# A change to a kernel

A Trainium2 kernel in raw Bass. Each change is traced through the code before it is run; then its result is given, and at the end why.

## The inputs

From the reference program:

~~~python
D_MODEL = 1024
BATCH = 1
SEQ = 256
DEPTH = 1
D_MIX = 1024
HG_HEADS = 4
HG_KDIM = 128
HG_VDIM = 128
HG_WIDTH = HG_HEADS * HG_VDIM
HG_CHUNK = 64
SW_HEADS = 4
SW_HDIM = 64
SW_WIDTH = SW_HEADS * SW_HDIM
SW_PATTERNS = ((128, 1), (512, 4), (2048, 16))
SW_BLOCK = 128
RK_HEADS = 4
RK_HDIM = 64
RK_WIDTH = RK_HEADS * RK_HDIM
RK_DECAY_LORA = 64
RK_AAA_LORA = 64
RK_MV_LORA = 32
RK_GATE_LORA = 128
RK_GN_EPS = 64e-5
HG_IN = 4 * HG_WIDTH
SW_IN = 3 * SW_WIDTH
RK_IN = 3 * RK_WIDTH + RK_DECAY_LORA + RK_AAA_LORA + RK_GATE_LORA
N_IN = HG_IN + SW_IN + RK_IN
D_FF = 2816
CONV_W = 3
PLE_DIM = 256
NORM_EPS = 1e-6
MEM_LEN = 256
EPS = 1e-6
NEG_INF = -1e30
CONV_WIDTH = 512
CONV_KERNEL = 31
NSA_HEADS = 8
HEAD_DIM = 64
NSA_WIDTH = NSA_HEADS * HEAD_DIM
NSA_KV_GROUPS = 2
HEADS_PER_GROUP = NSA_HEADS // NSA_KV_GROUPS
KV_WIDTH = NSA_KV_GROUPS * HEAD_DIM
MIX_WIDTH = CONV_WIDTH + NSA_WIDTH
ROT_DIM = HEAD_DIM // 4
ROPE_THETA = 500000.0
CMP_BLOCK = 32
CMP_STRIDE = 16
def setup_inputs(seed=0):
    out = dict(first_inputs(seed))
    for name, value in second_inputs(seed + 1).items():
        if name != "x":
            out[name + "_2"] = value
    return out
def setup_inputs(seed=0):
    import zlib
    import numpy as np
    out = dict(_drawn_inputs(seed))
    spreads = {}
    factors = {'norm_mix_g': 3.71,
     'norm_ffn_g': 4.109,
     'norm_ple_g': 8.0,
     'final_norm_g': 2.787,
     'hgrn_gnorm_g': 7.196,
     'rwkv_w2': 8.0,
     'rwkv_a0': 4.623,
     'rwkv_a2': 5.119,
     'rwkv_k_k': 6.656,
     'rwkv_k_a': 4.307,
     'rwkv_ln_w': 8.0,
     'rwkv_ln_b': 8.0,
     'ffn_conv_b': 4.439,
     'mix_norm_g_2': 5.917,
     'conv_dw_b_2': 3.35,
     'conv_ln_g_2': 6.249,
     'conv_ln_b_2': 7.512,
     'cmp_pos_2': 8.0,
     'cmp_b1_2': 8.0,
     'cmp_b2_2': 8.0,
     'mem_q_norm_g_2': 8.0,
     'mem_kv_norm_g_2': 8.0,
     'peer_norm_g_2': 8.0,
     'peer_w_q_2': 4.173,
     'peer_sub_keys_2': 4.145,
     'peer_u_2': 4.582,
     'peer_v_2': 4.157,
     'final_norm_g_2': 2.823}
    for name, (base, spread) in spreads.items():
        noise = np.random.default_rng([zlib.crc32(name.encode()), seed]).standard_normal(out[name].shape)
        drawn = base * np.exp(spread * noise) if base else spread * noise
        out[name] = jnp.asarray(drawn.astype(out[name].dtype))
    for name, factor in factors.items():
        out[name] = (out[name] * factor).astype(out[name].dtype)
    return out
~~~

## The kernel

This version passes the check below. Parts that the changes do not touch are left out, as marked.

~~~python
import concourse.bass as bass
import numpy as np
from concourse import mybir
from contextlib import ExitStack
F32 = mybir.dt.float32
F32R = mybir.dt.float32r
I32 = mybir.dt.int32
U32 = mybir.dt.uint32
ALU = mybir.AluOpType
ACT = mybir.ActivationFunctionType
AX = mybir.AxisListType
P = 128
T = 256
TT = T // P
D = 1024
KD = D // P
CW = 512
UNIT = 1024
UNITS = 4
EPS = 1e-6
NEG = -1e30
HG_H, HG_K, HG_C = 4, 128, 64
RK_H, RK_N, RK_C = 4, 64, 128
# ... lines 24 to 29 left out
CONV_K, CONV_T = 31, 4
CONV_PE = 20
NSA_H, NSA_G, NSA_D = 8, 2, 64
# ... lines 33 to 42 left out
EARLY = EARLY_SELECT + EARLY_GATES
# ... lines 44 to 48 left out
                "drhrdrdrdhdhrddddhrhrddddhddddrdrdddhrrrrhddrddhdrhrhhrhrdhddddddrddddhddddddddrddddddddrrdddddrdddd"
                "ddddddddddddrhm")
MEMORY_ORDER = ("ddddddddddddddddddaaddabbdddaabddabdddbaddbdaddaabeebbbedffeddddfddeddfddddddfedddfeeffddeeffddddddd"
# ... lines 52 to 58 stand in the diff
STREAM = {}
_at = 0
for _name, _count in (("w_in feature", 5), ("w_in token", 3), ("mem_k", 2), ("mem_v", 2), ("w_out", 2), ("ffn_up", 11), ("ple_proj, ffn_down", 6),
                      ("ple_gate", 2), ("w_in_2 token", 3), ("w_in_2 feature", 2), ("w_out_2", 2), ("mem_q", 2), ("mem_o", 2), ("peer_q", 4), ("peer early u", EARLY // 4),
                      ("peer early v", EARLY // 4), ("peer", (P - EARLY) // 2 + 1)):
    STREAM[_name] = (_at, _count)
    _at += _count
N_CHUNKS = _at
def columns_plan():
    plan, at = {}, 0
    for name, n in (("norm_mix_g", 8), ("norm_ffn_g", 8), ("norm_ple_g", 8), ("rwkv_mu", 8), ("rwkv_w0", 2),
                    ("rwkv_a0", 2), ("rwkv_k_k", 2), ("rwkv_k_a", 2), ("rwkv_r_k", 2),
# ... lines 71 to 77 stand in the diff
COLS, N_COLS = columns_plan()
ROWS_1 = {"hgrn_gnorm_g": (0, 512), "rwkv_ln_w": (512, 256), "rwkv_ln_b": (768, 256)}
def shape_constants():
    i = np.arange(P)
    token = np.arange(T)
    always = [np.eye(P), np.broadcast_to(i, (P, P))]
    first = []
    def from_left_to_right(b):
        left, right = i % b < b // 2, i % b >= b // 2
# ... lines 87 to 104 left out
    second = [rows(np.where(k <= q, 0.0, NEG)), rows(seen * 1.0), rows(np.where(seen, 0.0, NEG))]
# ... lines 106 to 110 left out
class Lane:
    def __init__(self, sem, chained):
        self.sem, self.chained, self.n, self.steps, self.known = sem, chained, 0, [], {}
        self.strand, self.last = "main", {"main": 0}
    def now(self):
        return (self.sem, self.last[self.strand])
    def wait(self, *needs):
        for need in needs:
            if need is None or need[1] <= 0:
                continue
            sem, value = need
            if self.known.get(id(sem), 0) < value:
                self.known[id(sem)] = value
                self.steps.append(lambda e, sem=sem, value=value: e.wait_ge(sem, value))
    def do(self, f, *needs, own=None):
        self.wait(*needs)
        if self.chained if own is None else own:
            self.wait(self.now())
        self.n += 1
        self.last[self.strand] = self.n
        self.steps.append(lambda e: f(e).then_inc(self.sem, 1))
        return self.now()
    def quiet(self, f, *needs):
        self.wait(*needs)
        self.steps.append(f)
# ... lines 136 to 140 left out
        self.pairs, self.free, self.strand = pairs, [()] * (2 * len(pairs)), "main"
        self.turn = {"main": 0}
        self.range = {"main": (4, 4)}
    def take(self, n=1):
        lo, count = self.range[self.strand]
        turn = self.turn[self.strand]
        if n == 2 and turn % 2:
            turn += 1
        at = lo + turn % count
        self.turn[self.strand] = turn + n
        needs = [x for b in range(at, at + n) for x in self.free[b]]
        return at, self.pairs[at // 2][:, at % 2 * 512:(at % 2 + n) * 512], needs
    def release(self, at, n, *tokens):
        for b in range(at, at + n):
            self.free[b] = tokens
def build(nc, stream, cols, rows, consts0, consts1, consts2, x, mem, positions, small_w, cmp_w1, cmp_w2, peer_keys, p_t, out):
    ctx = ExitStack()
    with ctx:
        def sb(name, shape, dt=F32):
            return ctx.enter_context(nc.sbuf_tensor(name, shape, dt))
        def sem(name):
            return ctx.enter_context(nc.semaphore(name))
# ... lines 163 to 168 left out
        xn = sb("xn", [P, TT, D])
        col = sb("col", [P, N_COLS])
        row = sb("row", [P, D])
        ident_iota = sb("ident_iota", [P, 2 * P])
        picks = sb("picks", [P, 3, T])
        ss = sb("ss", [P, 40])
        ident, iota = ident_iota[:, 0:P], ident_iota[:, P:2 * P]
        ps_chunk = [ctx.enter_context(nc.psum_tensor(f"ps_chunk{i}", [P, 1024], F32)) for i in range(2)]
        ps_misc = ctx.enter_context(nc.psum_tensor("ps_misc", [P, 4, 512], F32))
        misc = ps_misc[:, :, :].rearrange("p b n -> p (b n)")
        banks = Banks([ps_chunk[0][:, :], ps_chunk[1][:, :], misc[:, 0:1024], misc[:, 1024:2048]])
        s_w = [sem(f"s_w{i}") for i in range(UNITS)]
        s_hi1, s_hi = sem("s_hi1"), sem("s_hi")
        s_lo1, s_lo = sem("s_lo1"), sem("s_lo")
        s_use1, s_use = sem("s_use1"), sem("s_use")
        s_ev = sem("s_ev")
        s_out = sem("s_out")
        pe = Lane(sem("s_pe"), False)
        dve = Lane(sem("s_dve"), True)
# ... lines 188 to 191 left out
        def c(name, i=0, n=1):
            return col[:, COLS[name][0] + i:COLS[name][0] + i + n]
# ... lines 194 to 198 left out
        def phase(name, *tensors):
            memory_of.close()
            for key, shape, dt in tensors:
                places[key] = memory_of.enter_context(nc.sbuf_tensor(f"{name}_{key}", shape, dt))
# ... lines 203 to 216 left out
        chunk_at = [0]
# ... lines 218 to 268 left out
        through = []
# ... lines 270 to 298 left out
            def run(e):
                n, end = first, first + count
                while n < end and (n == first or n % 2):
                    body(e, n % 2, n, n // 2)
                    n += 1
                pairs = (end - n) // 2
                if pairs > 1:
                    with e.Fori(0, pairs) as i:
                        for slot in range(2):
                            body(e, slot, i * 2 + (n + slot), i + n // 2)
                    n += 2 * pairs
                while n < end:
                    body(e, n % 2, n, n // 2)
                    n += 1
            lane.steps.append(run)
        widths = {STREAM["w_in token"][0] + 2: RK_H * RK_N, STREAM["w_in_2 token"][0] + 1: 280}
        def split_hi(e, q, n, width=CW):
            e.wait_ge(s_w[q], n * 16 + 16)
            for part, used_up, made in ((0, s_use1, s_hi1), (1, s_use, s_hi)):
                if not isinstance(n, int) or UNITS * n + q >= 2:
                    e.wait_ge(used_up, n * UNITS + (q - 1))
                s = slice(part * CW, part * CW + width)
                e.activation(w_hi[q % 2][:, s], raw[q][:, s], ACT.Copy).then_inc(made, 1)
        def split_lo(e, q, n, parts=(0, 1), width=CW):
            for part, high, made in [((0, s_hi1, s_lo1), (1, s_hi, s_lo))[i] for i in parts]:
                e.wait_ge(high, n * UNITS + (q + 1))
                s = slice(part * CW, part * CW + width)
                e.tensor_tensor(w_lo[q % 2][:, s], raw[q][:, s], w_hi[q % 2][:, s].bitcast(F32),
                                ALU.subtract).then_inc(made, 1)
        halves_of_unit = ((0, s_lo1, s_use1), (1, s_lo, s_use))
        split_ahead = [1]
        def split_chunks(first, count, act_hooks=(), dve_hooks=(), more=0, ahead=2):
            begin = split_ahead[0]
            split_ahead[0] = ahead
            for lane, split, hooks in ((act, split_hi, act_hooks), (dve, split_lo, dve_hooks)):
# ... lines 334 to 344 left out
                def run(e, body=body, split=split, hooks=hooks):
                    body(e, first, 0, False, begin)
                    n, end = first + 1, first + count + min(more, 1)
                    pairs = (end - n) // 2
# ... lines 349 to 368 left out
                lane.wait((s_ev, first))
# ... lines 370 to 386 left out
                                skip_group_check=True)
            return last
        def room(e, n):
# ... lines 390 to 396 stand in the diff
            def first_two(e, slot, n):
                units = [(ps_chunk[slot][:, q * T:(q + 1) * T], (w_hi[q], w_lo[q])) for q in range(2)]
                for k in range(KD):
                    e.wait_ge(*by_k[k][0])
                    for q, (o, w) in enumerate(units):
# ... lines 402 to 404 left out
                for o, w in units:
                    for part, _, used_up in halves_of_unit:
                        low_x(e, o, w, range(4 * part, 4 * part + 4), by_k).then_inc(used_up, 1)
            def last_unit(e, slot, n):
                q = UNITS - 1
                w = (w_hi[q % 2], w_lo[q % 2])
                for t in range(TT):
                    for part, made, used_up in halves_of_unit:
# ... lines 413 to 415 left out
                        last = product3(e, ps_chunk[slot][:, t * CW:(t + 1) * CW],
                                        [x[:, k, t * P:(t + 1) * P] for x in (x_hi, x_lo)],
                                        [a[:, part * CW:(part + 1) * CW] for a in w], False, k == KD - 1)
                        if t == TT - 1:
# ... lines 420 to 425 stand in the diff
                for q in range(UNITS):
                    if fresh and not token_major and q < 2:
                        if q == 0:
                            first_two(e, slot, n)
# ... lines 430 to 434 left out
                    for part, made, used_up in halves_of_unit:
                        e.wait_ge(made, n * UNITS + (q + 1))
                        if token_major:
                            k = 2 * q + part
                            if fresh:
                                e.wait_ge(*by_k[k][0])
# ... lines 441 to 445 left out
                        else:
                            for k in range(4 * part, 4 * part + 4):
                                last = product3(e, ps_chunk[slot][:, q * T:(q + 1) * T],
                                                [a[:, k * P:(k + 1) * P] for a in w],
                                                [x[:, k, :] for x in (x_hi, x_lo)], k == 0, k == KD - 1)
# ... lines 451 to 457 stand in the diff
                return
            split_up_to[0] += 1
            width = widths.get(u // UNITS, CW)
            act.quiet(lambda e: split_hi(e, u % UNITS, u // UNITS, width))
            pool.quiet(lambda e: split_lo(e, u % UNITS, u // UNITS, (0,), width))
            if second:
                dve.quiet(lambda e: split_lo(e, u % UNITS, u // UNITS, (1,), width))
        def woven_products(u, n, q, part, some, token_major, ps, left, x_made=None, tile_end=False):
            width = widths.get(n, CW)
            w = (w_hi[u % 2], w_lo[u % 2])
            _, made, used_up = halves_of_unit[part]
            def run(e):
                e.wait_ge(made, u + 1)
                if token_major:
                    if q == 0 and part == 0 and n:
                        e.wait_ge(*left[some])
# ... lines 474 to 480 left out
                else:
                    if q % 2 == 0 and part == 0 and some == 0 and n:
                        e.wait_ge(*left[q // 2])
# ... lines 484 to 489 left out
                elif tile_end:
                    last.then_inc(s_tile, 1)
            pe.quiet(run)
        def woven_first_two(u, ps, left, by_k, i):
            units = [(ps[:, q * T:(q + 1) * T], (w_hi[q], w_lo[q])) for q in range(2)]
            def high(e):
                if i == 0 and u:
                    e.wait_ge(*left)
                for k in (2 * i, 2 * i + 1):
                    e.wait_ge(*by_k[k][0])
# ... lines 500 to 503 left out
            def low(e):
                o, w = units[i // 2 - 2]
                part = i % 2
                low_x(e, o, w, range(4 * part, 4 * part + 4), by_k).then_inc(halves_of_unit[part][2], 1)
            pe.quiet(high if i < 4 else low)
        def dense(first, count, token_major, evac, *needs, by_k=(), pairs=1, func=lambda n: ACT.Copy, midway=None,
                  scale=None):
            def left_by(n):
                return ((s_ev, n - 1),) * 2 if pairs == 2 else ((s_eva, dense_number[n - 1]) if n - 1 in dense_number else (s_ev, n), (s_ev, n))
            def products(u, part, some):
                n, q = divmod(u, UNITS)
                woven_products(u, n, q, part, some, token_major, ps_chunk[n % pairs], left_by(n),
                               by_k if token_major and n == first else None)
            def evacuate(u):
# ... lines 518 to 529 stand in the diff
            for n in range(first, first + count):
                dense_number[n] = len(dense_number) + 1
            units = range(first * UNITS, (first + count) * UNITS)
            if by_k and not token_major:
                woven_split(units[0])
                woven_split(units[1])
                for i in range(8):
                    woven_first_two(units[0], ps_chunk[first % pairs], left_by(first)[0], by_k, i)
                    if i == 4:
                        woven_split(units[2])
                    yield
# ... lines 541 to 546 stand in the diff
                        products(u, part, some)
                        if (part, some) == (0, 0):
                            woven_split(u + 1)
# ... lines 550 to 554 left out
        def dense_again(first, end):
            split_up_to[0], dense_end[0] = UNITS * first + split_ahead[0], UNITS * end + 1
            split_ahead[0] = 1
            pool.wait((s_lo1, split_up_to[0]))
        def evacuated(n, *lanes):
# ... lines 560 to 562 left out
            for lane in lanes:
                lane.wait((s_ev, n))
        def half_evacuated(n, *lanes):
# ... lines 566 to 568 left out
            for lane in lanes:
                lane.wait((s_eva, dense_number[n - 1]))
        def copy_hook(first, dst):
            def hook(e, slot, m):
                e.wait_ge(s_use, m * UNITS + UNITS)
                at = m - first
                e.activation(dst(at) if isinstance(at, int) else dst(bass.ds(at, 1)), ps_chunk[slot][:, :],
                             ACT.Copy).then_inc(s_ev, 1)
# ... lines 577 to 579 left out
        PART, BIAS, ROOT, INV = 0, 4, 6, 8
        diagonal = picks[:, 0, :].rearrange("p (t n) -> p t n", t=TT)
        s_part, s_sum = sem("s_part"), sem("s_sum_h")
# ... lines 583 to 586 left out
        def prepare_root():
            act.quiet(lambda e: e.activation(ss[:, 15:16], c("one"), ACT.Sqrt))
        def inverse_root(squared, bias, *needs, scale=1.0 / D):
            made = []
            for t in range(TT):
                root = act.do(lambda e, t=t: e.activation(ss[:, ROOT + t:ROOT + t + 1], ss[:, 2 + t:3 + t], ACT.Sqrt,
                                                          scale=scale, bias=bias(t)), squared[t](), *needs, own=False)
                dve.do(lambda e, t=t: e.reciprocal(ss[:, INV + t:INV + t + 1], ss[:, ROOT + t:ROOT + t + 1]), root)
                made.append(dve.do(lambda e, t=t: e.tensor_scalar(diagonal[:, t, :], ident, ss[:, INV + t:INV + t + 1],
                                                                  None, ALU.mult)))
            return made
        def keep_warm(n):
            at, ps, free = banks.take()
            pe.wait(*free)
            for _ in range(n):
                pe.quiet(mm(ps[:, 0:P], ident, ident))
            banks.release(at, 1)
        half_bias = lambda t: ss[:, BIAS + t:BIAS + t + 1]
        def scaled_x(src, gain, diagonals):
            taken = [banks.take() for _ in range(KD // 2)]
            place = lambda k: (2 * (k // 4) + k % 2, k // 2 % 2)
            turned = [None] * KD
            for k0 in (0, 4):
                for t in range(TT):
                    for k in (k0, k0 + 2, k0 + 1, k0 + 3):
                        b, i = place(k)
                        _, ps, free = taken[b]
                        turned[b] = pe.do(mm(ps[:, (2 * i + t) * P:(2 * i + t + 1) * P], src[:, t, k * P:(k + 1) * P],
                                             diagonal[:, t, :]), diagonals[t], *free)
            by_k = []
            for k in range(KD):
                b, i = place(k)
                by_k += into_x(taken[b][1][:, i * T:(i + 1) * T], k, gain, [turned[b]] + [by_k[k - 2][1] for _ in range(i)])
                if i:
                    banks.release(taken[b][0], 1, by_k[k][1])
            return by_k
        class HalfOfX:
# ... lines 624 to 629 left out
            def place(self, k):
                b, i = (k - self.k0) % 2, (k - self.k0) // 2
                return b, self.taken[b][1][:, i * T:(i + 1) * T]
            def tiles(self):
                return [self.k0 + i for i in range(4)]
            def turn(self, *ready):
                for t in range(TT):
                    for k in (self.k0, self.k0 + 2, self.k0 + 1, self.k0 + 3):
                        b, o = self.place(k)
# ... lines 639 to 644 stand in the diff
                    self.high[k] = act.do(lambda e, k=k, o=o: e.activation(x_hi[:, k, :], o, ACT.Copy, scale=self.gain(k)),
                                          self.turned[b], own=False)
            def lows(self, *some):
                for k in some or self.tiles():
                    b, o = self.place(k)
                    self.low[k] = dve.do(lambda e, k=k, o=o: e.scalar_tensor_tensor(
                        out=x_lo[:, k, :], in0=o, scalar=self.gain(k), in1=x_hi[:, k, :].bitcast(F32),
                        op0=ALU.mult, op1=ALU.subtract), self.high[self.k0 + 2 + b], own=False)
                    if k >= self.k0 + 2:
                        banks.release(self.taken[b][0], 1, self.low[k])
        class BothHalves:
            def __init__(self, *halves):
                self.halves = list(halves)
            def __getitem__(self, k):
                half = self.halves[k // 4]
                return half.high[k], half.low[k]
        def squares_of_tile(t, at, *needs, scratch=None):
            return act.do(lambda e: e.activation(xn[:, t, :] if scratch is None else scratch, h[:, t, :], ACT.Square,
                                                 accum_out=ss[:, at + t:at + t + 1]), *needs, own=False)
        def turn(srcs, needs, evac, rows_out=P, banks_n=1):
            at, ps, free = banks.take(banks_n)
            for i, s in enumerate(srcs):
                done = pe.do(lambda e, i=i, s=s: e.transpose(ps[0:rows_out, i * P:(i + 1) * P], s, ident),
                             *needs, *free)
            tokens = evac(ps[0:rows_out, 0:len(srcs) * P], done)
            banks.release(at, banks_n, *tokens)
            return tokens
# ... lines 672 to 678 left out
        def feature_major(src, gain, needs, k0=0, tiles=KD):
            by_k = []
            for b in range(tiles // 2):
                pieces = [src[:, t, k * P:(k + 1) * P] for k in (2 * b, 2 * b + 1) for t in range(TT)]
                def evac(ps, done, b=b):
                    by_k.extend(into_x(ps, k0 + 2 * b, gain, [done]))
                    return (by_k[-1][1],)
# ... lines 686 to 688 left out
            def evac(ps, done):
                if lane is act:
                    return (act.do(lambda e: e.activation(dst, ps, ACT.Copy), done),)
                return (dve.do(lambda e: e.tensor_copy(dst, ps), done),)
# ... lines 693 to 732 left out
        def add_projection(name, by_k=()):
# ... lines 734 to 751 left out
            def first_squares(e, slot, m):
                if m == first:
                    e.wait_ge(s_ev, first + 1)
                    for t in range(TT):
                        e.activation(xn[:, t, 0:CW], h[:, t, 0:CW], ACT.Square,
                                     accum_out=ss[:, PART + t:PART + t + 1]).then_inc(s_part, 1)
# ... lines 758 to 760 left out
        def woven_projection(name, order, x_parts, needs):
# ... lines 762 to 767 left out
            def first_half(e):
                e.wait_ge(s_use, first * UNITS + end_0)
                e.tensor_tensor(h[:, :, 0:CW], h[:, :, 0:CW],
                                ps_chunk[first % 2][:, :].rearrange("p (t n) -> p t n", t=TT), ALU.add).then_inc(s_ev, 1)
            def first_squares(e):
                e.wait_ge(s_ev, first + 1)
                for t in range(TT):
                    e.activation(xn[:, t, 0:CW], h[:, t, 0:CW], ACT.Square,
                                 accum_out=ss[:, PART + t:PART + t + 1]).then_inc(s_part, 1)
            def second_half(e):
                e.wait_ge(s_part, parts + TT)
                e.tensor_scalar(ss[:, BIAS:BIAS + TT], ss[:, PART:PART + TT], 1.0 / D, EPS, ALU.mult, ALU.add)
                for t in range(TT):
                    e.wait_ge(*((s_tile, tile), (s_use, first * UNITS + 2 * UNITS))[t])
# ... lines 782 to 784 left out
                e.sem_inc(s_ev, 1)
# ... lines 786 to 814 left out
        def part_of_x(src, first_q, count, t, x_parts):
            def evac(ps, done):
                hi, lo = (a[:, 2 * first_q:2 * (first_q + count), t * P:(t + 1) * P] for a in (x_hi, x_lo))
                ps = ps.rearrange("p (k n) -> p k n", n=P)
                a = act.do(lambda e: e.activation(hi, ps, ACT.Copy), done, own=False)
                return (dve.do(lambda e: e.tensor_tensor(lo, ps, hi.bitcast(F32), ALU.subtract), a, own=False),)
# ... lines 821 to 823 left out
        def split_second():
            if split_ahead[0] == 1:
                dve.wait((s_lo1, UNITS * chunk_at[0] + 1))
# ... lines 827 to 832 stand in the diff
            diagonals = inverse_root(squared, half_bias, *bias_made)
            split_second()
            return scaled_x(h, gain, diagonals)
# ... lines 836 to 850 left out
        squared = [lambda t=t: square(t, slice(0, D), 2 + t, have_x[t]) for t in range(TT)]
        diagonals = inverse_root(squared, lambda t: c("eps"))
# ... lines 853 to 858 left out
        turned = scaled_x(h, lambda k: c("norm_mix_g", k), diagonals)
# ... lines 860 to 1016 left out
        def rwkv():
# ... lines 1018 to 1021 left out
            U, RH = picks[:, 2, :], cut(T)
# ... lines 1023 to 1283 left out
        kv = nc.dram_tensor("memory_kv", [4, P, UNIT], F32, kind="Internal").ap()
# ... lines 1285 to 1326 left out
        weave(MIXERS_ORDER, dense=(0, 2, dense_chunks()), rwkv=(4, 4, rwkv_to_x()), hgrn=(2, 2, hgrn_and_windows()),
              memory=(0, 2, memory_tokens()))
# ... lines 1329 to 1334 left out
        added = added_by["w_out"]
# ... lines 1336 to 1408 left out
        def ffn_down(GT_hi, GT_lo, s_gl, first, count, into_p):
# ... lines 1410 to 1428 left out
            pe.wait((s_ev, first))
            pe.steps.append(down)
            act.wait((s_use, UNITS * first + 2))
# ... lines 1432 to 1435 left out
            def half_sum(t, half):
                cols = slice(half * CW, (half + 1) * CW)
                return dve.do(lambda e: e.tensor_tensor(h[:, t, cols], h[:, t, cols], ps_chunk[t][:, cols], ALU.add),
                              own=False)
            dve.wait((s_use1, UNITS * (first + count)))
            half_sums = [half_sum(t, 0) for t in range(TT)]
            squared = [square(t, slice(0, CW), PART + t, half_sums[t]) for t in range(TT)]
            dve.wait((s_use, UNITS * (first + count)))
            half_sums = [half_sum(t, 1) for t in range(TT)]
            dve.quiet(lambda e: e.sem_inc(s_ev, count), half_sums[-1])
# ... lines 1446 to 1450 left out
        added = ffn(added)
        def ple_and_norm(added):
            ple = places["ple"].rearrange("p (t n) -> p t n", t=TT)
# ... lines 1454 to 1460 stand in the diff
                at = m - first
                if at == 0:
# ... lines 1463 to 1494 stand in the diff
                    cols = halves[0]
                    for src, made, at, over in ((h, s_ple_sum, PART, gate), (xn, s_gain, 10, ple)):
                        for t in range(TT):
# ... lines 1498 to 1533 stand in the diff
            k2 = cut(consts2.shape[1])
            pos_raw = cut(TT)
            arena_free = (dve.now(), act.now())
            causal = k2[:, 0:512].rearrange("p (t n) -> p t n", t=TT)
            seen = k2[:, 512:544].rearrange("p (t n) -> p t n", t=TT)
            seen_add = k2[:, 544:576].rearrange("p (t n) -> p t n", t=TT)
            inv = k2[:, 576:584]
# ... lines 1541 to 1550 stand in the diff
                have_2 = load("second", pos_raw.bitcast(I32), positions)
                load("cmp", cmpw1.rearrange("p a b c -> p (a b c)"), cmp_w1)
# ... lines 1553 to 1565 stand in the diff
            U = cut(CONV_T, T + pad)
            Y = cut(CONV_T, T)
            half, side = CONV_PE // 2, P // 2
            block = [slice(0, side), slice(side, P)]
            diagonals = [cut(2, half, side), cut(2, half, side)]
            eye = cut(side)
            tiles = lambda n: Z2[:, n, :].rearrange("p (k t) -> p k t", t=T)
            taps = col[:, COLS["conv_dw_w_2"][0]:COLS["conv_dw_w_2"][0] + CONV_K * CONV_T].rearrange(
# ... lines 1574 to 1661 left out
                    def evac(ps, done, b=b):
                        for i in range(2):
                            k = 2 * b + i
                            last = act.do(lambda e, k=k, i=i: e.activation(
                                SF[:, k * T:(k + 1) * T], ps[:, i * T:(i + 1) * T], ACT.Silu, scale=c("conv_ln_g_2", k),
                                bias=c("conv_ln_b_2", k)), done, own=False)
                        return (last,)
# ... lines 1669 to 1674 left out
        def nsa(Z2, first, causal, seen, seen_add, inv, pos_raw, cmpw1, cmpw2, begin, x_parts):
# ... lines 1676 to 1683 left out
            GA = cut(TT, 24)
# ... lines 1685 to 1766 left out
                    def evac(ps, done, m=m):
                        ps = ps.rearrange("p (m t) -> p m t", t=T)
                        act.do(lambda e: e.activation(XK[0:64, m:m + 2, :], ps[0:64, :, :], ACT.Copy), done)
                        return (act.do(lambda e: e.activation(XK[64:128, m:m + 2, 0:T - 1], ps[64:128, :, 1:T], ACT.Copy)),)
# ... lines 1771 to 1824 left out
                yield from tile(0, (v, made["queries"]))
# ... lines 1826 to 2047 left out
        early = nc.dram_tensor("early_rows", [EARLY, P, T], F32, kind="Internal").ap()
# ... lines 2049 to 2280 left out
                def run(e):
                    def pair(m):
                        for b in range(2):
                            split(e, 2 * b + 1, m + first)
                            split(e, (2 * b + 2) % 4, m + (first + b))
                            work_on_row(e, b, m * 2 + b)
                    split(e, 0, first)
                    pair(0)
                    with e.Fori(1, rest // 2) as m:
                        pair(m)
                    split(e, 1, first + rest // 2)
# ... lines 2292 to 2327 left out
        added = mixers_2()
# ... lines 2329 to 2331 left out
        added = memory(added, *ends)
# ... lines 2333 to 2380 left out
    for n, units in (("q", feature_units), ("k", feature_units), ("v", token_units), ("o", token_units)):
# ... lines 2382 to 2385 left out
    for name, (first, count) in STREAM.items():
# ... lines 2387 to 2396 left out
    cols = np.zeros((P, N_COLS), np.float32)
    def put(name, value):
        at, n = COLS[name]
        cols[:, at:at + n] = value
    tiles = lambda v: v.reshape(-1, P).T
    for name, (at, n) in COLS.items():
        if name in a and name not in ("conv_dw_w_2", "cmp_b1_2", "cmp_b2_2", "cmp_pos_2"):
            put(name, tiles(a[name]))
    taps = np.concatenate([a["ffn_conv_w"][0], a["ffn_conv_b"]], 0)
# ... lines 2406 to 2414 left out
    for name, (at, n) in ROWS_1.items():
# ... lines 2416 to 2440 left out
~~~

## The check

Each version is built for the chip and then run in the instruction-level simulator with its race detector on. The run must end, and the outputs must be finite and agree with the reference within bounds. A version can fail by a data race, a semaphore race, a deadlock, NaN or inf, wrong values, a read of memory that it has not written, or a refusal by the build. The simulator fills memory that was never written with NaN and refuses most reads of bytes that still belong to an earlier tile.

## Change 1, to the kernel above

~~~diff
--- before.py
+++ after.py
@@ -52,7 +52,7 @@
                 "dddddddddddddddddddddabef")
 BY_HALVES = ((0, 0), (0, 1), (1, 0), (1, 1), (0, 2), (0, 3), (1, 2), (1, 3))
 LAST_QUARTER_LAST = ((0, 0), (0, 1), (1, 0), (1, 1), (0, 2), (1, 2), (0, 3), (1, 3))
-MIXERS_2_ORDER = ("ddddddddddkqddddqdddcdddddddddddqdddddddddddkqddddddckdkddddddddkcqdddddddddtdcqkkddqdtdddkdqdkcddkk"
+MIXERS_2_ORDER = ("dddddddnndddnnndnkqddddqdddcdddddddddddqdddddddddddkqddddddckdkddddddddkcqdddddddddtdcqkkddqdtdddkdqdkcddkk"
                   "kkkkkkcqddqdcdkqktddkdqqqkcddtqttttctktctkqttttdkcttttccttttddktttcqqkkkqqtdtttdqdtdkcttddktddctcqdd"
                   "cctctdcdcttcckdqqtkktdkttdqqtdttcqddtttttttdcckkdttdttqqtckttqtccttdtdcdccdcccccdccddkddckddddkqktqq"
                   "ccdcdtdtdqcccccccdkcddkqqdckkdqqkcqkqccckqqkc")
@@ -71,7 +71,7 @@
                     ("ffn_conv", 4 * 2 * NF), ("mix_norm_g_2", 8), ("conv_dw_w_2", CONV_K * CONV_T),
                     ("conv_dw_b_2", CONV_T), ("conv_ln_g_2", CONV_T), ("conv_ln_b_2", CONV_T), ("cmp_b1_2", 2),
                     ("cmp_b2_2", 1), ("cmp_pos_2", 32), ("mem_q_norm_g_2", 8), ("mem_kv_norm_g_2", 8),
-                    ("peer_norm_g_2", 8), ("eps", 1), ("gn_eps", 1), ("one", 1)):
+                    ("peer_norm_g_2", 8), ("final_norm_g", 8), ("eps", 1), ("gn_eps", 1), ("one", 1)):
         plan[name] = (at, n)
         at += n
     return plan, at
@@ -390,7 +390,7 @@
             if not isinstance(n, int) or n > 1:
                 e.wait_ge(s_ev, n - 1)
         s_tile, tiles_made = sem("s_tile"), [0]
-        def multiply(name, token_major, by_k=()):
+        def multiply(name, token_major, by_k=(), between=None):
             first, count = STREAM[name]
             if token_major:
                 tiles_made[0] += 1
@@ -420,6 +420,8 @@
                             last.then_inc(used_up, 1)
                     if t == 0:
                         last.then_inc(s_tile, 1)
+                        if between:
+                            between(e)
             def body(e, slot, n, half):
                 room(e, n)
                 fresh = isinstance(n, int) and n == first and by_k
@@ -451,7 +453,7 @@
                         last.then_inc(used_up, 1)
             over_chunks(pe, first, count, body)
             return first, count
-        s_eva = sem("s_eva")
+        s_eva, s_scaled, scaled_at = sem("s_eva"), sem("s_scaled"), [0]
         out_of_dense, half_out_of_dense = [0], [0]
         def woven_split(u, second=True):
             if not split_up_to[0] == u < dense_end[0]:
@@ -518,12 +520,29 @@
                 n, q = divmod(u, UNITS)
                 width = widths.get(n, CW)
                 for b in ((0, 1) if token_major and q == UNITS - 1 else (q // 2,) if not token_major and q % 2 else ()):
-                    def run(e, b=b):
+                    s = slice(b * CW, b * CW + width)
+                    left = (s_eva, s_ev)[b]
+                    def run(e, s=s, left=left, **scaled):
                         e.wait_ge(s_use, u + 1)
-                        s = slice(b * CW, b * CW + width)
-                        e.activation(evac(n)[:, s], ps_chunk[n % pairs][:, s],
-                                     func(n)).then_inc((s_eva, s_ev)[b], 1)
-                    act.quiet(run)
+                        e.activation(evac(n)[:, s], ps_chunk[n % pairs][:, s], func(n), **scaled).then_inc(left, 1)
+                    def by_token(e, s=s, left=left):
+                        e.wait_ge(s_use, u + 1)
+                        e.tensor_tensor(evac(n)[:, s].rearrange("p (k t) -> p k t", t=T),
+                                        ps_chunk[n % pairs][:, s].rearrange("p (k t) -> p k t", t=T),
+                                        scale[0].unsqueeze(1).broadcast_to([P, CW // T, T]),
+                                        ALU.mult).then_inc(s_scaled if func(n) != ACT.Copy else left, 1)
+                    def in_place(e, s=s, left=left, at=scaled_at[0] + 1):
+                        e.wait_ge(s_scaled, at)
+                        e.activation(evac(n)[:, s], evac(n)[:, s], func(n)).then_inc(left, 1)
+                    if scale is None:
+                        act.quiet(run)
+                    elif token_major:
+                        act.quiet(lambda e, run=run, b=b: run(e, scale=scale[0](b)), *scale[1])
+                    else:
+                        dve.quiet(by_token, *scale[1])
+                        if func(n) != ACT.Copy:
+                            scaled_at[0] += 1
+                            act.quiet(in_place)
                     if b == 0:
                         half_out_of_dense[0] = n + 1
             pe.wait(*needs)
@@ -541,6 +560,8 @@
                 evacuate(units[1])
                 units = units[2:]
             for u in units:
+                if midway and token_major and u == units[1]:
+                    midway()
                 woven_split(u)
                 for part in range(2):
                     for some in range(2):
@@ -639,6 +660,19 @@
                         self.turned[b] = pe.do(lambda e, k=k, t=t, o=o: e.transpose(
                             o[:, t * P:(t + 1) * P], self.src[:, t, k * P:(k + 1) * P], ident),
                             ready[t], *self.taken[b][2])
+            def turned_by(self, s_done, s_ready):
+                free = [need for b in range(2) for need in self.taken[b][2]]
+                def between(e):
+                    for sem, value in free:
+                        e.wait_ge(sem, value)
+                    for t in range(TT):
+                        e.wait_ge(s_ready[t], 1)
+                        for k in (self.k0, self.k0 + 2, self.k0 + 1, self.k0 + 3):
+                            b, o = self.place(k)
+                            last = e.transpose(o[:, t * P:(t + 1) * P], self.src[:, t, k * P:(k + 1) * P], ident)
+                    last.then_inc(s_done, 1)
+                self.turned = {b: (s_done, 1) for b in range(2)}
+                return between
             def highs(self):
                 for k in self.tiles():
                     b, o = self.place(k)
@@ -827,6 +861,13 @@
                 for lane, split in ((act, split_hi), (dve, split_lo)):
                     lane.quiet(lambda e, split=split, n=chunk_at[0]: split(e, 1, n))
                 split_ahead[0] = 2
+        def second_unit():
+            assert split_ahead[0] == 1
+            n, split_ahead[0] = chunk_at[0], 2
+            def second_low():
+                dve.wait((s_lo1, UNITS * n + 1))
+                dve.quiet(lambda e: split_lo(e, 1, n))
+            return lambda: act.quiet(lambda e: split_hi(e, 1, n)), second_low
         def normed_x(gain, added, *bias_made, warm=6):
             keep_warm(warm)
             squared = [lambda t=t: square(t, slice(CW, D), 2 + t, added[t]) for t in range(TT)]
@@ -1454,7 +1495,13 @@
             gate = cut(TT, D)
             have_gain = load("gain", row[:, :], rows[1:2, :].broadcast_to([P, D]))
             t = normed_x(lambda k: c("norm_ple_g", k), added[:TT], *added[TT:], warm=12)
-            first, count = multiply("ple_gate", True, t)
+            both_gains = lambda k: ss[:, 30 + k:31 + k]
+            dve.do(lambda e: e.tensor_tensor(ss[:, 30:38], c("final_norm_g", 0, 8), c("mix_norm_g_2", 0, 8), ALU.mult),
+                   own=False)
+            s_ple_sum = [sem(f"s_ple_sum{t}") for t in range(TT)]
+            s_turned = sem("s_turned")
+            next_x = HalfOfX(h, 0, both_gains)
+            first, count = multiply("ple_gate", True, t, next_x.turned_by(s_turned, s_ple_sum))
             tile = tiles_made[0]
             halves = [slice(0, CW), slice(CW, D)]
             def hook(e, slot, m):
@@ -1463,32 +1510,16 @@
                     e.wait_ge(s_use, m * UNITS + UNITS)
                     e.activation(gate[:, :, halves[0]], ps_chunk[slot][:, :].rearrange("p (t n) -> p t n", t=TT),
                                  ACT.Sigmoid).then_inc(s_ev, 1)
+            def gated_sum(e, slot, m):
+                if m != first:
                     return
+                cols = halves[0]
+                e.wait_ge(s_ev, first + 1)
                 for t in range(TT):
-                    e.wait_ge(*((s_tile, tile), (s_use, m * UNITS + UNITS))[t])
-                    e.activation(gate[:, t, halves[1]], ps_chunk[slot][:, t * CW:(t + 1) * CW],
-                                 ACT.Sigmoid).then_inc(s_gate, 1)
-                e.wait_ge(s_gate, TT)
-                e.sem_inc(s_ev, 1)
-            def gated_sum(e, slot, m):
-                at = m - first
-                cols = halves[at]
-                if at == 0:
-                    e.wait_ge(s_ev, first + 1)
-                else:
-                    e.wait_ge(s_square, 2 * TT)
-                    e.tensor_scalar(ss[:, 12:14], ss[:, PART:PART + TT], EPS / D, EPS * EPS, ALU.mult,
-                                    ALU.add).then_inc(s_bias, 1)
-                    e.wait_ge(s_bias, 1)
-                    e.scalar_tensor_tensor(out=ss[:, 12:14], in0=ss[:, 10:12], scalar=1.0 / D, in1=ss[:, 12:14],
-                                           op0=ALU.mult, op1=ALU.add).then_inc(s_bias, 1)
-                for t in range(TT):
-                    if at:
-                        e.wait_ge(s_gate, t + 1)
                     e.tensor_tensor(gate[:, t, cols], gate[:, t, cols], ple[:, t, cols], ALU.mult).then_inc(s_ple, 1)
-                    e.wait_ge(s_ple, at * TT + t + 1)
+                    e.wait_ge(s_ple, t + 1)
                     e.tensor_tensor(h[:, t, cols], h[:, t, cols], gate[:, t, cols], ALU.add).then_inc(s_ple_sum[t], 1)
-                    e.wait_ge(s_ple_sum[t], at + 1)
+                    e.wait_ge(s_ple_sum[t], 1)
                     e.tensor_tensor(xn[:, t, cols], h[:, t, cols], row[:, cols], ALU.mult).then_inc(s_gain[t], 1)
             def first_squares(e, slot, m):
                 if m == first:
@@ -1498,36 +1529,52 @@
                             e.wait_ge(made[t], 1)
                             e.activation(over[:, t, cols], src[:, t, cols], ACT.Square,
                                          accum_out=ss[:, at + t:at + t + 1]).then_inc(s_square, 1)
-            s_ple, s_gate, s_square, s_bias = (sem(n) for n in ("s_ple", "s_gate", "s_square", "s_bias"))
-            s_ple_sum, s_gain = ([sem(f"s_{n}{t}") for t in range(TT)] for n in ("ple_sum", "gain"))
+            s_ple, s_square = sem("s_ple"), sem("s_square")
+            s_gain = [sem(f"s_gain{t}") for t in range(TT)]
             dve.wait(have_gain)
             split_chunks(first, count, act_hooks=(hook, first_squares), dve_hooks=(gated_sum,), ahead=1)
-            def squares_of(t):
-                own = act.do(lambda e: e.activation(gate[:, t, halves[1]], h[:, t, halves[1]], ACT.Square,
-                                                    accum_out=ss[:, 16 + t:17 + t]), (s_ple_sum[t], 2), own=False)
-                both = act.do(lambda e: e.activation(ple[:, t, halves[1]], xn[:, t, halves[1]], ACT.Square,
-                                                     accum_out=ss[:, 2 + t:3 + t]), (s_gain[t], 2), own=False)
-                if t == 0:
-                    prepare_root()
-                added = dve.do(lambda e: e.scalar_tensor_tensor(
-                    out=ss[:, BIAS + t:BIAS + t + 1], in0=ss[:, 16 + t:17 + t], scalar=EPS / D, in1=ss[:, 12 + t:13 + t],
-                    op0=ALU.mult, op1=ALU.add), own, (s_bias, 2), (s_ple_sum[t], 2), (s_gain[t], 2))
-                act.wait(added)
-                return both
-            return [lambda t=t: squares_of(t) for t in range(TT)]
-        def own_norm():
+            second = first + 1
+            cols = halves[1]
+            gate_made, sum_made = [None] * TT, [None] * TT
+            def gate_of(t):
+                gate_made[t] = act.do(lambda e: e.activation(gate[:, t, cols], ps_chunk[second % 2][:, t * CW:(t + 1) * CW],
+                                                             ACT.Sigmoid),
+                                      ((s_tile, tile), (s_use, second * UNITS + UNITS))[t], own=False)
+            def sum_of(t):
+                v = dve.do(lambda e: e.tensor_tensor(gate[:, t, cols], gate[:, t, cols], ple[:, t, cols], ALU.mult),
+                           gate_made[t], own=False)
+                sum_made[t] = dve.do(lambda e: e.tensor_tensor(h[:, t, cols], h[:, t, cols], gate[:, t, cols], ALU.add), v,
+                                     own=False)
+            second_high, second_low = second_unit()
+            gate_of(0)
+            next_x.highs()
+            gate_of(1)
+            act.quiet(lambda e: e.sem_inc(s_ev, 1), gate_made[1])
+            second_high()
+            sum_of(0)
+            next_x.lows(0, 1)
+            sum_of(1)
+            second_low()
+            next_x.lows(2, 3)
+            gained = [dve.do(lambda e, t=t: e.tensor_tensor(xn[:, t, cols], h[:, t, cols], row[:, cols], ALU.mult),
+                             own=False) for t in range(TT)]
+            return next_x, both_gains, sum_made, gained, s_square
+        def own_norm(*turned):
+            act.wait(*turned)
+            dve.wait(*turned)
             at = ss[:, 16:18]
             sums = dve.do(lambda e: e.tensor_tensor(at, at, ss[:, PART:PART + TT], ALU.add))
             root = act.do(lambda e: e.activation(at, at, ACT.Sqrt, scale=1.0 / D, bias=c("eps")), sums)
             inverse = dve.do(lambda e: e.reciprocal(at, at), root)
             dve.do(lambda e: e.tensor_scalar(h[:, 0, :], xn[:, 0, :], ss[:, 16:17], None, ALU.mult))
             return act.do(lambda e: e.activation(h[:, 1, :], xn[:, 1, :], ACT.Copy, scale=ss[:, 17:18]), inverse)
-        squared = ple_and_norm(added)
+        next_x, both_gains, sum_made, gained, s_square = ple_and_norm(added)
         def mixers_2():
-            keep_warm(20)
-            diagonals = inverse_root(squared, half_bias)
-            split_second()
-            t = scaled_x(xn, lambda k: c("mix_norm_g_2", k), diagonals)
+            other_x = HalfOfX(h, 4, both_gains)
+            t = BothHalves(next_x, other_x)
+            inverse, over_root, bias = ss[:, 38:40], ss[:, 6:8], ss[:, 4:6]
+            per_token = picks[:, 0, :]
+            scales, inverse_made = [], []
             phase("mixers_2", ("arena", [P, 33280], F32))
             Z2 = cut(5, 1024)
             cmpw1, cmpw2 = cut(2, 16, P), cut(2 * NSA_D)
@@ -1541,10 +1588,48 @@
             first = STREAM["w_in_2 token"][0]
             dense_again(first, STREAM["mem_q"][0])
             x_parts, normed_ends = {}, []
+            def other_half():
+                other_x.turn(*sum_made)
+                other_x.highs()
+                other_x.lows()
+            def norm():
+                scratch = picks[:, 0:2, :].rearrange("p a n -> p (a n)")
+                half = slice(CW, D)
+                for t in range(TT):
+                    act.do(lambda e, t=t: e.activation(scratch, h[:, t, half], ACT.Square, accum_out=ss[:, 16 + t:17 + t]),
+                           sum_made[t])
+                    both = act.do(lambda e, t=t: e.activation(scratch, xn[:, t, half], ACT.Square,
+                                                              accum_out=ss[:, 2 + t:3 + t]), gained[t])
+                    yield
+                dve.wait((s_square, 2 * TT))
+                dve.do(lambda e: e.tensor_scalar(bias, ss[:, PART:PART + TT], EPS / D, EPS * EPS, ALU.mult, ALU.add))
+                dve.do(lambda e: e.scalar_tensor_tensor(out=bias, in0=ss[:, 10:12], scalar=1.0 / D, in1=bias,
+                                                        op0=ALU.mult, op1=ALU.add))
+                v = dve.do(lambda e: e.scalar_tensor_tensor(out=bias, in0=ss[:, 16:18], scalar=EPS / D, in1=bias,
+                                                            op0=ALU.mult, op1=ALU.add), both)
+                yield
+                for t in range(TT):
+                    root = act.do(lambda e, t=t: e.activation(over_root[:, t:t + 1], ss[:, 2 + t:3 + t], ACT.Sqrt,
+                                                              scale=1.0 / D, bias=bias[:, t:t + 1]), v, own=False)
+                yield
+                inverse_made.append(dve.do(lambda e: e.reciprocal(inverse, over_root), root))
+                yield
+                wide = picks[:, 2, :].rearrange("p (t n) -> p t n", t=TT)
+                v = dve.do(lambda e: e.tensor_copy(wide, inverse.unsqueeze(2).broadcast_to([P, TT, P])))
+                at, ps, free = banks.take()
+                for t in range(TT):
+                    done = pe.do(lambda e, t=t: e.transpose(ps[:, t * P:(t + 1) * P], wide[:, t, :], ident), v, *free)
+                v = dve.do(lambda e: e.tensor_copy(per_token, ps[:, 0:T]), done)
+                banks.release(at, 1, v)
+                scales.append(v)
+                yield
             def dense_chunks():
-                yield from dense(*STREAM["w_in_2 token"], True, lambda n: Z2[:, n - first, :], by_k=t, pairs=2)
+                yield from dense(*STREAM["w_in_2 token"], True, lambda n: Z2[:, n - first, :], by_k=t, pairs=2,
+                                 midway=other_half, scale=(lambda b: inverse[:, b:b + 1], inverse_made))
+                while not scales:
+                    yield "early"
                 yield from dense(*STREAM["w_in_2 feature"], False, lambda n: Z2[:, n - first, :], pairs=2,
-                                 func=lambda n: ACT.Sigmoid if n == first + 4 else ACT.Copy)
+                                 func=lambda n: ACT.Sigmoid if n == first + 4 else ACT.Copy, scale=(per_token, scales))
                 yield from woven_projection("w_out_2", BY_HALVES, x_parts, normed_ends)
             def begin():
                 load("second", k2, consts2, *arena_free)
@@ -1553,13 +1638,15 @@
                 load("cmp", cmpw2, cmp_w2)
                 have_cmp = load("cmp", row[:, :], rows[2:3, :].broadcast_to([P, D]))
                 yield
-                normed_ends.append(own_norm())
+                while not inverse_made:
+                    yield "early"
+                normed_ends.append(own_norm(*[other_x.turned[b] for b in range(2)]))
                 yield
                 return have_2, have_cmp
             keys, queries = nsa(Z2, first, causal, seen, seen_add, inv, pos_raw, cmpw1, cmpw2, begin, x_parts)
             conv, taps = conv_module(Z2, first, x_parts)
             weave(MIXERS_2_ORDER, dense=(0, 4, dense_chunks()), conv=(0, 4, conv), keys=(4, 2, keys()),
-                  queries=(6, 2, queries()), taps=(0, 2, taps))
+                  queries=(6, 2, queries()), taps=(0, 2, taps), norm=(5, 1, norm()))
             return added_by["w_out_2"]
         def conv_module(Z2, first, x_parts):
             pad = CONV_K - 1
~~~

### Trace

1. Hunks in order.
 - `MIXERS_2_ORDER` gains six `n` letters.
 - `columns_plan` gains `final_norm_g` (8 columns, 32 bytes per partition).
 - `multiply` takes `between`, which `last_unit` calls after token tile 0.
 - `s_scaled` is new.
 - `evacuate` in `dense` gets scaled forms: ACT for tokens; DVE (`by_token`) then perhaps ACT (`in_place`) for features.
 - `midway` is called before `units[1]`.
 - `turned_by` puts transposes inside the PE stream, and `second_unit` splits `split_second` in two.
 - `ple_and_norm` is rewritten: gains in `ss[:, 30:38]`, `next_x` in two misc banks, `sum_of`, `gained`.
 - `own_norm` takes tokens.
 - `mixers_2` gets `other_x`, `norm()` on bank 5, `per_token` in `picks[:, 0, :]` and `inverse` in `ss[:, 38:40]`.

2. Column packing. Does anyone write `final_norm_g` in `col`? The host loop does `put(name, tiles(a[name]))` for each name of `COLS` found in `a` except four that it excludes, and `final_norm_g` is not one of the four; the vector is 1024 long, so 128 by 8 fits. SBUF growth is 32 bytes, and the total cannot be formed from the printed lines.

3. `turned_by`. Can the transposes stall PE for ever? They wait for `s_ple_sum[t] >= 1`, raised by `gated_sum` for chunk `first`. That waits for `s_ev >= first + 1`, raised by the ACT hook on the first chunk's products. Nothing there needs tile 1 of the last unit, so no cycle. The transposes read `h` columns 0:512, while `sum_of` writes 512:1024.

4. Does `next_x.highs()` overwrite `x_hi` that PE still reads? It writes k = 0..3 after `s_turned`. In token-major order `k = 2 * q + part`, so the last unit (q = 3) uses k = 6 and 7 only. PE matmuls finish in program order, so units 0..2 are done by `s_turned`. Disjoint.

5. Gains in `ss[:, 30:38]`. The DVE write precedes `gated_sum` on the same FIFO. ACT reads after `s_turned`, which follows `s_ple_sum`; DVE's `lows` follow `self.high`. That chain covers the write.

6. Banks. `next_x` and `other_x` take two each, successively, from the four of main's `(4, 4)`, so they are distinct. `lows` waits for `high[k0 + 2 + b]`, so both ACT reads of a bank precede DVE's. `norm` takes bank 5 at its sixth `n`; `other_x.lows()` was emitted at `midway`, before the first `n`, so `free[5]` holds its token. The first `k` follows the release.

7. `second_unit`. `split_hi(e, 1, n)` waits for `s_use1 >= 4n`, which is the end of ple_gate. `split_ahead` becomes 2, so `dense_again` starts at `4 * first + 2` as before.

8. Chunk evacuation of ple_gate. `gate_of(0)` waits for `(s_tile, tile)` and reads tile 0's bank while PE fills tile 1's. `sem_inc(s_ev, 1)` follows `gate_made[1]`. With `pairs=2` the next chunk waits for `s_ev >= first - 1`, enough for its slot.

9. The second-half chain on DVE:
 - `sum_of(0)`: multiply, then add into `h[:, 0, 512:]` after waiting for `v`.
 - `next_x.lows(0, 1)`: waits for `high[2]` and `high[3]`.
 - `sum_of(1)`: multiply, wait for its `v`, then add into `h[:, 1, 512:]` with `own=False`.
 - `second_low`: waits for `(s_lo1, 4n + 1)`, then `split_lo` waits for `s_hi1` and `s_hi`, both `4n + 2`.
 - `next_x.lows(2, 3)`: its needs are already in `known`, so no wait is emitted.
 - `gained`: `xn = h * row`, `own=False`, with no needs at all.

10. Is the read of `h` in `gained[0]` ordered after `sum_made[0]`? The wait for `v` in `sum_of(1)` is on the DVE semaphore at a number above `sum_made[0]`, so yes.

11. Is `gained[1]` ordered after `sum_made[1]`? The wait for `v` is below `sum_made[1]`. `s_lo1 >= 4n + 1` comes from an earlier split. `s_hi1` and `s_hi` come from ACT, whose `second_high` follows `gate_made[1]` and never waits for `sum_made[1]`. `do` skips `self.now()` because `own=False`. No wait observes that add. The removed `gated_sum` waited for `s_ple_sum[t]` at `at + 1` before the same multiply, and this wait went with it. The Trainium skill's VectorE page says the DRAIN does not make a same-engine read-after-write safe without a semaphore. It also says one intervening op removed the staleness when measured; here two `split_lo` subtractions, two `lows` and `gained[0]` intervene. That concerns values on silicon; in semaphore terms the pair stays unordered.

12. `norm` and `own_norm`. Squares wait for `sum_made[t]` and `gained[t]`. The bias op waits for `both`, roots for `v`, the reciprocal for `root`. `own_norm` overwrites `h` after waiting for `other_x.turned`, and `begin` holds it until `inverse_made`. Both are available before the first `q`.

13. Could `s_ev` be met by the wrong increment, with ACT and DVE both raising it? The first feature chunk's q = 3 unit needs a `split_hi` that appears to follow the last token evacuation on ACT, but part of that loop is left out. The printed order points to increments in chunk order. `in_place` waits for `s_scaled` from a `by_token` already emitted. `by_token` has one PSUM input, which DVE allows.

14. Weighing. Values come out right, and the slot and bank chains hold. The fault met first is the multiply in `gained[1]`, which reads `h[:, 1, 512:]` written by `sum_made[1]` on the same pipelined engine with no semaphore between. It is in the fixed program order, so a detector that counts waits should report it on every schedule; a detector that accepts intervening instructions would let it through. A data race is the forecast.

Verdict before the run: it fails with a data race (chance of passing: 36 in 100).

### Result

The version failed with a data race.

~~~text
RaceCondition: Single-core race (core 0)
READ(h) without proper synchronization with prior op WRITE(h) which is DVE instruction #545, but this READ is only synchronized with DVE instructions through #544.
Prior Instruction I-7626 : DVE TensorTensor wait:S[s_dve]>=215 out=[dt.float32@h_set+1536:[[2048, 128], [1, 512]]] in=[dt.float32@h_set+1536:[[2048, 128], [1, 512]], dt.float32@ffn_arena_set+7168:[[8192, 128], [1, 512]]] op=AluOpType.add  update:S[s_dve]++1
Current Instruction I-7635 : DVE TensorTensor out=[dt.float32@xn_set+1536:[[2048, 128], [1, 512]]] in=[dt.float32@h_set+1536:[[2048, 128], [1, 512]], dt.float32@row_set+512:[[1024, 128], [1, 512]]] op=AluOpType.mult  update:S[s_dve]++1
~~~

## Trying a fix

Step 11 found it: I-7626 is `sum_made[1]`, DVE #545, and I-7635 is `gained[1]`, ordered only through #544. A repair can supply the add's own count; `sum_made[t]` as a need does so for both tiles, without chaining the other instructions.

~~~diff
--- before.py
+++ after.py
@@ -1558,5 +1558,5 @@
             next_x.lows(2, 3)
             gained = [dve.do(lambda e, t=t: e.tensor_tensor(xn[:, t, cols], h[:, t, cols], row[:, cols], ALU.mult),
-                             own=False) for t in range(TT)]
+                             sum_made[t], own=False) for t in range(TT)]
             return next_x, both_gains, sum_made, gained, s_square
         def own_norm(*turned):
~~~

`Lane.do` now emits a wait for `sum_made[1]` before `gained[1]`; tile 0's need is already known. The add is earlier on the same engine and does not depend on the multiply, so no cycle arises, and no count or space changes. The remaining risk is a fault hidden behind this one: the mixed ACT and DVE increments of `s_ev` and `s_eva`, the new `norm` strand, or the left-out parts of `dense` and `weave`. That leaves passing more likely than not. Chance of passing: 66 in 100.

The patched version passed the check.

The run confirms that the missing order was the only fault that the check met; the patched version was not run on a chip. The patch cures it and keeps the whole change. For tile 1 `gained` now waits for the add that it reads. For tile 0 no wait is emitted, since `known` already holds a higher number. No other instruction is chained, and no other place to mend shows in the printed lines.

## Why change 1 failed

A read needs a wait that covers its producer, or on the same engine a wait or an explicit drain: the wait may be for the producer's own count or a later one, or for an increment that is itself ordered after the producer. The message shows the lack: the read is synchronized only through #544, and the add is #545. The Trainium skill's VectorE page agrees that the DRAIN does not make a same-engine read-after-write safe. The old `gated_sum` was protected by `e.wait_ge(s_ple_sum[t], at + 1)`.

That page also measured one intervening op removing the staleness, and five DVE ops stand here, so harm on a chip is doubtful and was not run.

The trace in hindsight. The forecast was right. Steps 10 and 11 decided it, and both hold: tile 0 is ordered and tile 1 is not. The failing run settled the doubt in step 14: intervening instructions do not satisfy the detector.

The patched version differs only in this need and passes. For the simulator, that settles the points for which steps 6, 12 and 13 rested on left-out lines (bank taking, where `begin` runs, the order of `s_ev`), and the FIFO-based chain of step 5.

To carry over. When semaphore waits written by hand become lane calls with `own=False`, check for every read of a value made on the same engine that some wait covers the producer, directly or through a later increment ordered after it, for the last tile as well as the first. A wait on the step before the producer does not count.
